# Replacement of the deferred per-engine instruction lists by direct emission from inside five nested engine blocks

A Trainium2 kernel in raw Bass, reviewed for correctness before it was run.

## The reference

~~~python
import jax, jax.numpy as jnp
from jax import lax
import numpy as np
D_MODEL = 2048
BATCH = 1
SEQ = 256
DEPTH = 1
POOL_WINDOWS = (2, 4, 8, 16)
POOL_GROUPS = 4
POOL_WIDTH = D_MODEL // 2
POOL_GROUP_DIM = POOL_WIDTH // POOL_GROUPS
GLA_HEADS = 4
GLA_KEY_DIM = D_MODEL // 2
GLA_VALUE_DIM = D_MODEL
GLA_HEAD_K = GLA_KEY_DIM // GLA_HEADS
GLA_HEAD_V = GLA_VALUE_DIM // GLA_HEADS
GLA_GATE_RANK = 16
GLA_GATE_TAU = 16.0
GLA_CHUNK = 64
D_FF = -(-8 * D_MODEL // (3 * 256)) * 256
N_BRANCHES = 2
EPS = 1e-6
IN_SIZES = (POOL_WIDTH, GLA_KEY_DIM, GLA_KEY_DIM, GLA_VALUE_DIM, GLA_GATE_RANK, GLA_VALUE_DIM, N_BRANCHES * D_MODEL)
D_IN = sum(IN_SIZES)
def rms_norm(x, g):
    xf = x.astype(jnp.float32)
    y = xf * lax.rsqrt(jnp.mean(xf * xf, axis=-1, keepdims=True) + EPS)
    return (y * g.astype(jnp.float32)).astype(x.dtype)
def split_combined(z):
    idx = [int(i) for i in np.cumsum(IN_SIZES)[:-1]]
    return jnp.split(z, idx, axis=-1)
def pool_mixer(p, w_pool, pool_scale):
    B, T, _ = p.shape
    pg = p.reshape(B, T, POOL_GROUPS, POOL_GROUP_DIM).astype(jnp.float32)
    cs = jnp.concatenate([jnp.zeros((B, 1, POOL_GROUPS, POOL_GROUP_DIM), jnp.float32),
                          jnp.cumsum(pg, axis=1)], axis=1)
    pos = jnp.arange(T)
    outs = []
    for g, w in enumerate(POOL_WINDOWS):
        c = cs[:, :, g]
        lo = jnp.maximum(pos + 1 - w, 0)
        win_sum = c[:, 1:] - jnp.take(c, lo, axis=1)
        count = (pos + 1 - lo).astype(jnp.float32)
        outs.append(win_sum / count[None, :, None] - pg[:, :, g])
    d = jnp.stack(outs, axis=2).astype(p.dtype)
    y = jnp.einsum('btgc,gcd->btgd', d, w_pool).reshape(B, T, POOL_WIDTH)
    return y * pool_scale
def gla_chunked(q, k, v, log_a):
    B, T, H, dk = q.shape
    dv = v.shape[-1]
    nC = T // GLA_CHUNK
    C = GLA_CHUNK
    def chunks(t):
        return t.astype(jnp.float32).reshape(B, nC, C, H, t.shape[-1]).transpose(1, 0, 3, 2, 4)
    qc = chunks(q) * (dk ** -0.5)
    kc, vc = chunks(k), chunks(v)
    Gc = jnp.cumsum(chunks(log_a), axis=3)
    mask = jnp.tril(jnp.ones((C, C), dtype=bool))
    def step(S, inp):
        qi, ki, vi, Gi = inp
        o_inter = jnp.einsum('bhik,bhkv->bhiv', qi * jnp.exp(Gi), S)
        diff = Gi[:, :, :, None, :] - Gi[:, :, None, :, :]
        decay = jnp.exp(jnp.where(mask[:, :, None], diff, -jnp.inf))
        A = jnp.einsum('bhik,bhjk,bhijk->bhij', qi, ki, decay)
        o_intra = jnp.einsum('bhij,bhjv->bhiv', A, vi)
        G_last = Gi[:, :, -1]
        k_dec = ki * jnp.exp(G_last[:, :, None] - Gi)
        S_new = jnp.exp(G_last)[..., None] * S + jnp.einsum('bhjk,bhjv->bhkv', k_dec, vi)
        return S_new, o_inter + o_intra
    S0 = jnp.zeros((B, H, dk, dv), jnp.float32)
    _, o = lax.scan(step, S0, (qc, kc, vc, Gc))
    return o.transpose(1, 0, 3, 2, 4).reshape(B, T, H, dv).astype(v.dtype)
def first_inputs(seed: int = 0) -> dict:
    key = jax.random.key(seed)
    ks = jax.random.split(key, 20)
    f32 = jnp.float32
    L = DEPTH
    def nrm(k, shape, fan_in):
        return jax.random.normal(k, shape, f32) * (fan_in ** -0.5)
    def gain(k, shape):
        return 1.0 + 0.05 * jax.random.normal(k, shape, f32)
    return {
        "x": jax.random.normal(ks[0], (BATCH, SEQ, D_MODEL), f32),
        "norm_mix_pre": gain(ks[1], (L, D_MODEL)),
        "w_in": nrm(ks[2], (L, D_MODEL, D_IN), D_MODEL),
        "w_gate_up": nrm(ks[3], (L, GLA_GATE_RANK, GLA_KEY_DIM), GLA_GATE_RANK),
        "b_gate": 0.1 * jax.random.normal(ks[4], (L, GLA_KEY_DIM), f32),
        "w_pool": nrm(ks[5], (L, POOL_GROUPS, POOL_GROUP_DIM, POOL_GROUP_DIM), POOL_GROUP_DIM),
        "pool_scale": gain(ks[6], (L, POOL_WIDTH)),
        "gla_norm": gain(ks[7], (L, GLA_HEAD_V)),
        "w_branch_a": nrm(ks[8], (L, POOL_WIDTH, D_MODEL), POOL_WIDTH),
        "w_branch_b": nrm(ks[9], (L, GLA_VALUE_DIM, D_MODEL), GLA_VALUE_DIM),
        "b_branch_gates": 0.01 * jax.random.normal(ks[10], (L, N_BRANCHES, D_MODEL), f32),
        "w_out": nrm(ks[11], (L, D_MODEL, D_MODEL), D_MODEL),
        "norm_mix_post": gain(ks[12], (L, D_MODEL)),
        "norm_ffn_pre": gain(ks[13], (L, D_MODEL)),
        "w_ffn_gate": nrm(ks[14], (L, D_MODEL, D_FF), D_MODEL),
        "w_ffn_up": nrm(ks[15], (L, D_MODEL, D_FF), D_MODEL),
        "w_ffn_down": nrm(ks[16], (L, D_FF, D_MODEL), D_FF),
        "norm_ffn_post": gain(ks[17], (L, D_MODEL)),
    }
def first_block(x, norm_mix_pre, w_in, w_gate_up, b_gate, w_pool, pool_scale, gla_norm,
              w_branch_a, w_branch_b, b_branch_gates, w_out, norm_mix_post,
              norm_ffn_pre, w_ffn_gate, w_ffn_up, w_ffn_down, norm_ffn_post):
    B, T, _ = x.shape
    for l in range(DEPTH):
        h = rms_norm(x, norm_mix_pre[l])
        z = h @ w_in[l]
        p, q, k, v, g_lr, r, gate_logits = split_combined(z)
        y_a = pool_mixer(p, w_pool[l], pool_scale[l]) @ w_branch_a[l]
        log_a = jax.nn.log_sigmoid((g_lr @ w_gate_up[l] + b_gate[l]).astype(jnp.float32)) / GLA_GATE_TAU
        o = gla_chunked(q.reshape(B, T, GLA_HEADS, GLA_HEAD_K),
                        k.reshape(B, T, GLA_HEADS, GLA_HEAD_K),
                        v.reshape(B, T, GLA_HEADS, GLA_HEAD_V),
                        log_a.reshape(B, T, GLA_HEADS, GLA_HEAD_K))
        o = rms_norm(o, gla_norm[l]).reshape(B, T, GLA_VALUE_DIM) * jax.nn.silu(r)
        y_b = o @ w_branch_b[l]
        gates = jax.nn.sigmoid(gate_logits.reshape(B, T, N_BRANCHES, D_MODEL) + b_branch_gates[l])
        mixed = (gates[:, :, 0] * y_a + gates[:, :, 1] * y_b) @ w_out[l]
        x = x + rms_norm(mixed, norm_mix_post[l])
        h = rms_norm(x, norm_ffn_pre[l])
        f = (jax.nn.silu(h @ w_ffn_gate[l]) * (h @ w_ffn_up[l])) @ w_ffn_down[l]
        x = x + rms_norm(f, norm_ffn_post[l])
    return x
DEPTH_2 = 2
MEM_TOKENS = 256
ROPE_THETA = 10000.0
Q_BLOCK = 128
MLA_HEADS = D_MODEL // 256
QK_NOPE_DIM = 128
QK_ROPE_DIM = 64
QK_HEAD_DIM = QK_NOPE_DIM + QK_ROPE_DIM
V_HEAD_DIM = 128
Q_LORA_RANK = D_MODEL // 4
KV_LORA_RANK = D_MODEL // 8
MLA_WIDTH = MLA_HEADS * V_HEAD_DIM
CONV_WIDTH = D_MODEL // 4
CONV_K = 3
MEM_HEADS = 4
MEM_HEAD_DIM = D_MODEL // 16
MEM_WIDTH = MEM_HEADS * MEM_HEAD_DIM
MIX_WIDTH = MLA_WIDTH + CONV_WIDTH + MEM_WIDTH
IN_SPLITS = (Q_LORA_RANK, KV_LORA_RANK, QK_ROPE_DIM, CONV_WIDTH, CONV_WIDTH, CONV_WIDTH, MEM_WIDTH, MIX_WIDTH)
IN_COLS = Q_LORA_RANK + KV_LORA_RANK + QK_ROPE_DIM + 3 * CONV_WIDTH + MEM_WIDTH + MIX_WIDTH
def rmsnorm(x, g):
    x32 = x.astype(jnp.float32)
    y = x32 * lax.rsqrt(jnp.mean(x32 * x32, axis=-1, keepdims=True) + EPS)
    return (y * g.astype(jnp.float32)).astype(x.dtype)
def rope_tables(positions):
    inv_freq = 1.0 / (ROPE_THETA ** (jnp.arange(0, QK_ROPE_DIM, 2, dtype=jnp.float32) / QK_ROPE_DIM))
    ang = positions.astype(jnp.float32)[..., None] * inv_freq
    return jnp.cos(ang), jnp.sin(ang)
def apply_rope(x, cos, sin):
    half = x.shape[-1] // 2
    x32 = x.astype(jnp.float32)
    x1, x2 = x32[..., :half], x32[..., half:]
    return jnp.concatenate([x1 * cos - x2 * sin, x2 * cos + x1 * sin], axis=-1).astype(x.dtype)
def split_cols(z):
    idx = list(np.cumsum(IN_SPLITS)[:-1])
    return jnp.split(z, idx, axis=-1)
def mla_attention(q, k, v):
    b, s, h, dq = q.shape
    nb = s // Q_BLOCK
    scale = QK_HEAD_DIM ** -0.5
    qb = q.reshape(b, nb, Q_BLOCK, h, dq).transpose(1, 0, 2, 3, 4)
    def block(qi):
        sc = jnp.einsum('bqhd,bkhd->bhqk', qi, k).astype(jnp.float32) * scale
        p = jax.nn.softmax(sc, axis=-1).astype(v.dtype)
        return jnp.einsum('bhqk,bkhd->bqhd', p, v)
    o = lax.map(block, qb)
    return o.transpose(1, 0, 2, 3, 4).reshape(b, s, h * V_HEAD_DIM)
def short_gated_conv(gb, gc, xin, w):
    u = gc * xin
    up = jnp.pad(u, ((0, 0), (1, 1), (0, 0)))
    conv = up[:, :-2] * w[0] + up[:, 1:-1] * w[1] + up[:, 2:] * w[2]
    return gb * conv
def memory_attention(q, mem_n, w_mk, w_mv):
    b, m, _ = mem_n.shape
    mk = (mem_n @ w_mk).reshape(b, m, MEM_HEADS, MEM_HEAD_DIM)
    mv = (mem_n @ w_mv).reshape(b, m, MEM_HEADS, MEM_HEAD_DIM)
    sc = jnp.einsum('bshd,bmhd->bhsm', q, mk).astype(jnp.float32) * (MEM_HEAD_DIM ** -0.5)
    p = jax.nn.softmax(sc, axis=-1).astype(mv.dtype)
    o = jnp.einsum('bhsm,bmhd->bshd', p, mv)
    return o.reshape(b, q.shape[1], MEM_WIDTH)
def second_inputs(seed: int = 0) -> dict:
    key = jax.random.key(seed)
    ks = jax.random.split(key, 16)
    f32 = jnp.float32
    def w(k, shape, fan_in):
        return jax.random.normal(k, shape, f32) * (fan_in ** -0.5)
    def gain(k, shape):
        return 1.0 + 0.02 * jax.random.normal(k, shape, f32)
    x = jax.random.normal(ks[0], (BATCH, SEQ, D_MODEL), f32)
    mem = jax.random.normal(ks[1], (BATCH, MEM_TOKENS, D_MODEL), f32)
    offset = jax.random.randint(ks[2], (BATCH, 1), 0, 4096, dtype=jnp.int32)
    positions = (offset + jnp.arange(SEQ, dtype=jnp.int32)[None, :]).astype(jnp.int32)
    return {
        "x": x,
        "mem": mem,
        "positions": positions,
        "pre_norm_g": gain(ks[3], (DEPTH_2, D_MODEL)),
        "w_in": w(ks[4], (DEPTH_2, D_MODEL, IN_COLS), D_MODEL),
        "q_norm_g": gain(ks[5], (DEPTH_2, Q_LORA_RANK)),
        "w_uq": w(ks[6], (DEPTH_2, Q_LORA_RANK, MLA_HEADS * QK_HEAD_DIM), Q_LORA_RANK),
        "kv_norm_g": gain(ks[7], (DEPTH_2, KV_LORA_RANK)),
        "w_ukv": w(ks[8], (DEPTH_2, KV_LORA_RANK, MLA_HEADS * (QK_NOPE_DIM + V_HEAD_DIM)), KV_LORA_RANK),
        "conv_w": w(ks[9], (DEPTH_2, CONV_K, CONV_WIDTH), CONV_K),
        "mem_norm_g": gain(ks[10], (DEPTH_2, D_MODEL)),
        "w_mk": w(ks[11], (DEPTH_2, D_MODEL, MEM_WIDTH), D_MODEL),
        "w_mv": w(ks[12], (DEPTH_2, D_MODEL, MEM_WIDTH), D_MODEL),
        "w_o": w(ks[13], (DEPTH_2, MIX_WIDTH, D_MODEL), MIX_WIDTH),
        "post_norm_g": gain(ks[14], (DEPTH_2, D_MODEL)),
    }
def second_block(x, mem, positions, pre_norm_g, w_in, q_norm_g, w_uq, kv_norm_g, w_ukv, conv_w,
              mem_norm_g, w_mk, w_mv, w_o, post_norm_g):
    b, s, _ = x.shape
    cos, sin = rope_tables(positions)
    for l in range(DEPTH_2):
        h = rmsnorm(x, pre_norm_g[l])
        z = h @ w_in[l]
        q_lat, kv_lat, k_pe, gb, gc, xin, q_mem, gate = split_cols(z)
        q = (rmsnorm(q_lat, q_norm_g[l]) @ w_uq[l]).reshape(b, s, MLA_HEADS, QK_HEAD_DIM)
        q = jnp.concatenate([q[..., :QK_NOPE_DIM],
                             apply_rope(q[..., QK_NOPE_DIM:], cos[:, :, None, :], sin[:, :, None, :])], axis=-1)
        kv = (rmsnorm(kv_lat, kv_norm_g[l]) @ w_ukv[l]).reshape(b, s, MLA_HEADS, QK_NOPE_DIM + V_HEAD_DIM)
        k_nope, v = kv[..., :QK_NOPE_DIM], kv[..., QK_NOPE_DIM:]
        k_pe = apply_rope(k_pe, cos, sin)
        k = jnp.concatenate([k_nope, jnp.broadcast_to(k_pe[:, :, None, :], (b, s, MLA_HEADS, QK_ROPE_DIM))], axis=-1)
        a_out = mla_attention(q, k, v)
        c_out = short_gated_conv(gb, gc, xin, conv_w[l])
        mem_n = rmsnorm(mem, mem_norm_g[l])
        m_out = memory_attention(q_mem.reshape(b, s, MEM_HEADS, MEM_HEAD_DIM), mem_n, w_mk[l], w_mv[l])
        y = jnp.concatenate([a_out, c_out, m_out], axis=-1) * jax.nn.silu(gate)
        o = y @ w_o[l]
        x = x + rmsnorm(o, post_norm_g[l])
    return x
def setup_inputs(seed=0):
    out = dict(first_inputs(seed))
    for name, value in second_inputs(seed + 1).items():
        if name != "x":
            out[name + "_2"] = value
    return out
def reference(
    x, norm_mix_pre, w_in, w_gate_up, b_gate, w_pool, pool_scale, gla_norm, w_branch_a,
    w_branch_b, b_branch_gates, w_out, norm_mix_post, norm_ffn_pre, w_ffn_gate, w_ffn_up,
    w_ffn_down, norm_ffn_post, mem_2, positions_2, pre_norm_g_2, w_in_2, q_norm_g_2, w_uq_2,
    kv_norm_g_2, w_ukv_2, conv_w_2, mem_norm_g_2, w_mk_2, w_mv_2, w_o_2, post_norm_g_2,
):
    x = first_block(
        x, norm_mix_pre, w_in, w_gate_up, b_gate, w_pool, pool_scale, gla_norm, w_branch_a,
        w_branch_b, b_branch_gates, w_out, norm_mix_post, norm_ffn_pre, w_ffn_gate, w_ffn_up,
        w_ffn_down, norm_ffn_post,
    )
    return second_block(
        x, mem_2, positions_2, pre_norm_g_2, w_in_2, q_norm_g_2, w_uq_2, kv_norm_g_2, w_ukv_2,
        conv_w_2, mem_norm_g_2, w_mk_2, w_mv_2, w_o_2, post_norm_g_2,
    )
_drawn_inputs = setup_inputs
def setup_inputs(seed=0):
    import zlib
    import numpy as np
    out = dict(_drawn_inputs(seed))
    spreads = {}
    factors = {'b_branch_gates': 8.0,
     'q_norm_g_2': 8.0,
     'kv_norm_g_2': 8.0,
     'mem_norm_g_2': 8.0,
     'post_norm_g_2': 3.627}
    for name, (base, spread) in spreads.items():
        noise = np.random.default_rng([zlib.crc32(name.encode()), seed]).standard_normal(out[name].shape)
        drawn = base * np.exp(spread * noise) if base else spread * noise
        out[name] = __import__('jax').numpy.asarray(drawn.astype(out[name].dtype))
    for name, factor in factors.items():
        out[name] = (out[name] * factor).astype(out[name].dtype)
    return out
~~~

## The kernel before

This version passed the check below.

Parts that the change does not touch are left out, as marked.

~~~python
from contextlib import ExitStack
from types import CellType, FunctionType
import numpy as np
import concourse.bass as bass
from concourse import mybir
F32 = mybir.dt.float32
F32R = mybir.dt.float32r
I32 = mybir.dt.int32
ACT = mybir.ActivationFunctionType
ALU = mybir.AluOpType
AX = mybir.AxisListType
T = 256
DM = 2048
KD = DM // 128
DFF = 5632
EPS = 1e-6
NRAW, NSPLIT, AHEAD = 6, 4, 3
LEVELS = (32, 16, 8, 4, 2, 1)
TWO_PI = 6.283185307179586
C_ID, C_M, C_MASK, C_DEC, C_INV = 0, 128, 128 + 896, 128 + 2 * 896, 256 + 2 * 896
C_END = C_INV + 32
GAINS = {}
_at = 0
for _n, _w in (("mix_pre", 16), ("ffn_pre", 16), ("pre0", 16), ("pre1", 16), ("mem0", 16), ("mem1", 16),
               ("q0", 4), ("q1", 4), ("kv0", 2), ("kv1", 2), ("gla", 4), ("pool", 8), ("conv0", 12), ("conv1", 12)):
    GAINS[_n] = (_at, _w)
    _at += _w
G_END = _at
def shape_constants():
    c = np.zeros((128, C_END), np.float32)
    c[:, C_ID:C_ID + 128] = np.eye(128, dtype=np.float32)
    for l, m in enumerate(LEVELS):
        for i in range(128):
            ref = (i // (2 * m)) * 2 * m + m - 1
            lo, hi = (ref + 1, i) if i > ref else (i + 1, ref)
            c[lo:hi + 1, C_M + l * 128 + i] = 1.0 / 16.0
            if i <= ref:
                c[i, C_MASK + l * 128 + ref + 1:C_MASK + l * 128 + ref + 1 + m] = 1.0 / 16.0
    for i in range(128):
        c[(i // 64) * 64:i + 1, C_M + 6 * 128 + i] = 1.0 / 16.0
        c[i, C_MASK + 6 * 128 + i] = 1.0 / 16.0
        c[i + 1:(i // 64) * 64 + 64, C_DEC + i] = 1.0 / 16.0
    inv = 1.0 / (np.float32(10000.0) ** (np.arange(0, 64, 2, dtype=np.float32) / np.float32(64)))
    c[:, C_INV:C_INV + 32] = inv.astype(np.float32)
    pm = np.zeros((256, 4, 256), np.float64)
    for g, w in enumerate((2, 4, 8, 16)):
        for t in range(256):
            lo = max(t + 1 - w, 0)
            pm[lo:t + 1, g, t] = 1.0 / (t + 1 - lo)
            pm[t, g, t] -= 1.0
    pool = pm.astype(np.float32).reshape(2, 128, 1024).transpose(1, 0, 2).reshape(128, 2048)
    return c, np.ascontiguousarray(pool)
def frozen(fn, seen):
    if not isinstance(fn, FunctionType) or not fn.__closure__:
        return fn
    if fn not in seen:
        seen[fn] = fn
        cells = tuple(CellType(frozen(c.cell_contents, seen)) for c in fn.__closure__)
        seen[fn] = FunctionType(fn.__code__, fn.__globals__, fn.__name__, fn.__defaults__, cells)
    return seen[fn]
class Queues:
    def __init__(self, nc, ctx):
        self.nc, self.ctx = nc, ctx
        self.lists = {e: [] for e in ("tensor", "vector", "scalar", "gpsimd", "sync")}
        self.sems, self.count = {}, {}
        self.waited = {e: {} for e in self.lists}
    def sem(self, name):
        if name not in self.sems:
            self.sems[name] = self.ctx.enter_context(self.nc.semaphore(name))
            self.count[name] = 0
        return self.sems[name]
    def put(self, engine, stage, fn, waits, by=1):
        sem = self.sem(stage)
        need = {}
        for w in waits:
            if w is not None:
                need[w[0]] = max(need.get(w[0], 0), w[1])
        for name, value in need.items():
            if self.waited[engine].get(name, 0) < value:
                self.waited[engine][name] = value
                self.lists[engine].append(lambda e, s=self.sems[name], v=value: e.wait_ge(s, v))
        self.count[stage] += by
        fn = frozen(fn, {})
        self.lists[engine].append(lambda e: fn(e).then_inc(sem, by))
        return stage, self.count[stage]
    def pe(self, fn, *waits, stage="pe_bg"):
        return self.put("tensor", stage, fn, waits)
    def dve(self, fn, *waits, stage="dve_bg"):
        return self.put("vector", stage, fn, waits)
    def act(self, fn, *waits, stage="act_bg"):
        return self.put("scalar", stage, fn, waits)
    def pool(self, fn, *waits, stage="pool"):
        return self.put("gpsimd", stage, fn, waits)
    def dma(self, stage, out, in_, *waits):
        return self.put("sync", stage, lambda e: e.dma_start(out, in_), waits, by=16)
class Halves:
    def __init__(self, h, l):
        self.h, self.l, self.ready, self.read = h, l, {}, None
class Group:
    def __init__(self, act, cols, kts, per, fin, gain=None):
        self.act, self.cols, self.kts, self.per, self.fin, self.gain = act, cols, kts, per, fin, gain
        self.n = sum(w for _, w in cols)
        self.renews = ()
def chain(*gens):
    for g in gens:
        yield from g
def build(nc, a, cst, cpool, gains, out):
    with ExitStack() as ctx:
        q = Queues(nc, ctx)
        base = 1152
        def at(name, shape, off, dt=F32):
            return nc.alloc_sbuf_tensor_at(name, shape, dt, offset=base + int(off * 1024))
        ident = at("ident", [128, 128], 0)
        gain = at("gain", [128, G_END], 0.5)
        st = at("st", [128, 256], 1.5)
        junk = at("junk", [128, 512], 2.5)
        cM = at("cM", [128, 896], 4.5)
        cMask = at("cMask", [128, 7, 128], 8)
        cDec = at("cDec", [128, 128], 11.5)
        raw = [at(f"raw{i}", [128, 1024], 12 + 4 * i) for i in range(NRAW)]
        wh = [at(f"wh{i}", [128, 1024], 36 + 4 * i, F32R) for i in range(NSPLIT)]
        wl = [at(f"wl{i}", [128, 1024], 52 + 4 * i, F32R) for i in range(NSPLIT)]
        RA, RB, RC = 68, 100, 132
        def halves(name, nk, off_h, off_l):
            return Halves(at(name + "h", [128, nk, T], off_h, F32R), at(name + "l", [128, nk, T], off_l, F32R))
        pm = [ctx.enter_context(nc.psum_tensor(f"pm{i}", [128, 2, 512], F32)) for i in range(2)]
        pb = {i: ctx.enter_context(nc.psum_tensor(f"pb{i}", [128, 512], F32)) for i in (4, 5, 6, 7)}
        pm_free = [(), ()]
        bank_free = {4: (), 5: (), 6: (), 7: ()}
        busy = set()
        done = {}
        def acquire(*banks):
            for b in banks:
                if b not in busy:
                    busy.add(b)
                    return b
            return None
        def release(b, *tokens):
            bank_free[b] = tokens
            busy.discard(b)
        cols = [0]
        def stat(n):
            cols[0] += n
            return st[:, cols[0] - n:cols[0]]
        gens = []
        def spawn(g):
            gens.append(g)
        def pump():
            for g in list(gens):
                try:
                    next(g)
                except StopIteration:
                    gens.remove(g)
        def until(cond):
            n = 0
            while not cond():
                assert gens and n < 20000, "nothing left to wait for"
                pump()
                n += 1
        def gcol(name, i):
            o = GAINS[name][0] + i
            return gain[:, o:o + 1]
        t_c = [q.dma("d_c0", ident[:, :], cst[:, C_ID:C_ID + 128])]
        def split(ps_view, dst, kt0, n, gname, gi, toks):
            if gname is None:
                h = q.act(lambda e: e.activation(dst.h[:, kt0:kt0 + n, :], ps_view, ACT.Copy), *toks, stage="act_h")
                return q.dve(lambda e: e.tensor_tensor(dst.l[:, kt0:kt0 + n, :], ps_view,
                                                       dst.h[:, kt0:kt0 + n, :].bitcast(F32), ALU.subtract),
                             h, stage="dve_l")
            for j in range(n):
                h = q.act(lambda e, j=j: e.activation(dst.h[:, kt0 + j, :], ps_view[:, j, :], ACT.Copy,
                                                      scale=gcol(gname, gi + j)), *toks, t_gain, stage="act_h")
            for j in range(n):
                l = q.dve(lambda e, j=j: e.scalar_tensor_tensor(
                    dst.l[:, kt0 + j, :], ps_view[:, j, :], gcol(gname, gi + j),
                    dst.h[:, kt0 + j, :].bitcast(F32), ALU.mult, ALU.subtract), h, t_gain, stage="dve_l")
            return l
        def transposes(src, toks, nft, dst, kt0, gname=None, gi=0, free=(), after=None):
            pending = None
            def evacuate(p):
                b, i, n, t = p
                view = pb[b][:, 0:n * T].rearrange("p (n t) -> p n t", t=T)
                l = split(view, dst, kt0 + i, n, gname, gi + i, (t, *free))
                release(b, l)
# ... lines 185 to 280 left out
        def stream(groups):
# ... lines 282 to 287 left out
            for g in groups:
# ... lines 289 to 316 left out
                def finish(g=g, acc=acc, tok=tok, pair=pair):
                    def free_now(*toks):
                        pm_free[pair] = toks
                    yield from g.fin(acc, tok, free_now)
                spawn(finish())
                pair = 1 - pair
# ... lines 323 to 326 left out
        t_x = [q.dma(f"d_x{h}", X0[:, h, :], x_in[:, h, :]) for h in range(2)]
        t_gain = q.dma("d_g", gain[:, :], gains)
        t_M = q.dma("d_cm", cM[:, :], cst[:, C_M:C_M + 896])
        t_M = q.dma("d_cm", cMask[:, :, :].rearrange("p a b -> p (a b)"), cst[:, C_MASK:C_MASK + 896])
        t_M = q.dma("d_cm", cDec[:, :], cst[:, C_DEC:C_DEC + 128])
        neg_half = stat(2)
        t_nh = q.pool(lambda e: e.memset(neg_half, -0.5))
# ... lines 334 to 353 left out
        wpool = at("wpool", [128, 8, T], RC + 24)
        t_pm = q.dma("d_pm", poolM[:, :, :, :].rearrange("p a g t -> p (a g t)"), cpool)
        t_wp = q.dma("d_wp", wpool[:, :, :], a["w_pool"][0].rearrange("g (c p) d -> p (g c) d", p=128))
        paT = halves("paT", 8, RC + 32, RC + 40)
# ... lines 358 to 409 left out
        def fin_g(acc, tok, free_now):
# ... lines 411 to 429 left out
            for i in range(4):
# ... lines 431 to 433 left out
                t1 = q.pe(lambda e, half=half, c=c, b=b: e.matmul(
                    pb[b][:, :], glrT[0:17, half * 128:half * 128 + 128], wgu[:, c * 512:(c + 1) * 512],
                    start=True, stop=True), t, t_wgu, *bank_free[b])
                yield
                lo = la[:, half, c * 512:(c + 1) * 512]
# ... lines 439 to 455 left out
        HV = [at(f"hv{h}", [128, 2, 512], RC + 8 * h) for h in range(4)]
        HQ = [at(f"hq{h}", [128, 2, T], RC + 8 * h + 4) for h in range(4)]
        HK = [at(f"hk{h}", [128, 2, T], RC + 8 * h + 6) for h in range(4)]
        oTp = [halves(f"oT{h}", 4, RC + 8 * h, RC + 8 * h + 4) for h in range(4)]
        class Heads:
            read = None
            ready = {}
            class part:
                def __init__(self, which):
                    self.which = which
                def __getitem__(self, i):
# ... lines 467 to 471 left out
        STG = [at(f"stg{i}", [128, 2, 512], 180 + 4 * i) for i in range(2)]
# ... lines 473 to 476 left out
        AT = at("AT", [128, 2, 128], 192)
        TMP = at("TMP", [128, 7, 128], 193)
        ktm = [at(f"ktm{i}", [128, 2, T], 208.5 + 2 * i) for i in range(2)]
        kexp = at("kexp", [128, 2, T], 212.5)
        E = at("E", [128, 2, 7, T], RB + 16)
# ... lines 482 to 491 left out
        def fin_qk(h):
            def fin(acc, tok, free_now):
                while done["head"] < h - 2 or (s := take4()) is None:
                    yield
                i, f = s
                S = ring4[i]
# ... lines 498 to 505 left out
                def put(ft, c, tr):
                    hin[h, "q" if ft < 2 else "k"] = c
                    last.append(tr)
                yield from copy_transposed(lambda ft, half: S[:, half, ft * 128:(ft + 1) * 128], (t,), 4,
                                           lambda i, n: (HQ if i == 0 else HK)[h][:, :, :], put, free=w)
                ring4_free[s[0]] = (tk, last[-1])
# ... lines 512 to 539 left out
        def head(h):
            while done["head"] != h - 1 or "la" not in done or (4 in busy) or (5 in busy):
                yield
            busy.update((4, 5))
            Q, K, V = HQ[h], HK[h], HV[h]
# ... lines 545 to 547 left out
            for ft in range(2):
                for half in range(2):
                    c0 = h * 256 + ft * 128
                    lhs = la[:, half, c0:c0 + 128]
                    t1 = q.pe(lambda e, lhs=lhs: e.matmul(pb[4][:, :], lhs, cM[:, 0:512], start=True, stop=True),
                              lat, t_M, *fr[4])
                    t2 = q.pe(lambda e, lhs=lhs: e.matmul(pb[5][:, 0:384], lhs, cM[:, 512:896], start=True, stop=True),
                              *fr[5])
                    yield
# ... lines 557 to 564 left out
            def dec(e):
                for half in range(2):
                    ins = e.matmul(pb[4][:, half * T:half * T + T], cDec[:, :], la[:, half, h * 256:h * 256 + 256],
                                   start=True, stop=True)
                return ins
            t1 = q.pe(dec, *fr[4])
# ... lines 571 to 621 left out
            R = ring4[ri]
            for half in range(2):
                tsl = slice(half * 128, half * 128 + 128)
                to = q.pe(lambda e, half=half: e.matmul(pb[4][:, :], AT[:, half, :], V[:, half, :], start=True, stop=False,
                                                        skip_group_check=True), ta, hin[h, "v"], *fr[4])
                for sub in range(2):
                    c = half * 2 + sub
                    rows = slice(sub * 64, sub * 64 + 64)
                    tok64 = slice(c * 64, c * 64 + 64)
                    if c > 0:
                        def inter(e, rows=rows, tok64=tok64):
                            for ft in range(2):
                                ins = e.matmul(pb[4][rows, :], E[:, ft, 6, tok64], Sst[:, ft, :], start=False,
                                               stop=(ft == 1), skip_group_check=True)
                            return ins
                        to = q.pe(inter, ts_)
                        last_s_read = to
                    if c < 3:
                        for ft in range(2):
                            t1 = q.pe(lambda e, half=half, ft=ft, rows=rows: e.matmul(
                                pb[5][:, :], kd[rows, half, ft * 128:ft * 128 + 128], V[rows, half, :],
                                start=True, stop=True), tk, *fr[5])
                            yield
                            if c == 0:
# ... lines 646 to 674 left out
            lastt = []
            yield from transposes(lambda ft, half: R[:, half, ft * 128:(ft + 1) * 128], lambda ft: on, 4, oT_h, 0,
                                  "gla", 0, free=(to,), after=lastt.append)
            ring4_free[ri] = (lastt[-1],)
            for k in range(4):
                oT.ready[h * 4 + k] = oT_h.ready[k]
            done["oT", h] = True
        mixT = halves("mixT", 16, RB, RB + 16)
        BI = [at(f"bi{i}", [128, 512], 196.5 + 2 * i) for i in range(2)]
# ... lines 684 to 687 left out
        def fin_gate(c, br):
            i = bi_n[0] % 2
            bi_n[0] += 1
            def fin(acc, tok, free_now):
# ... lines 692 to 696 left out
                G = ring4[r]
# ... lines 698 to 707 left out
        def fin_branch(c, br):
            def fin(acc, tok, free_now):
# ... lines 710 to 712 left out
                G = ring4[r]
# ... lines 714 to 724 left out
                yield
                yield from transposes(lambda ft, half: G0[:, half, ft * 128:(ft + 1) * 128], lambda ft: (t,), 4, mixT,
                                      4 * c, free=(done["gla_end"],), after=lastt.append)
                ring4_free[r0] = (lastt[-1],)
                done["mix", c] = lastt[-1]
            return fin
        X = at("X", [128, 2, DM], RC)
        WO = at("WO", [128, 2, DM], RC + 16)
        BC = at("BC", [128, DM], RC + 32)
        MEM = at("MEM", [128, 2, DM], RC + 40)
# ... lines 735 to 751 left out
        def residual(tag, WOt, Xt, ssq, xt, dstT, gname, sq_next, rs_next, free, out_dma=False):
# ... lines 753 to 764 left out
            if out_dma:
                o = out.rearrange("b (h p) d -> p (b h) d", p=128)
                for c in range(4):
                    add(c)
                    for half in range(2):
                        done["out"] = q.dma("d_out", o[:, half, c * 512:(c + 1) * 512],
                                            Xt[:, half, c * 512:(c + 1) * 512], txs[c, half])
                return
            lastt = []
            add(0)
            for c in range(4):
                if c < 3:
                    add(c + 1)
                yield from transposes(lambda ft, half: Xt[:, half, (4 * c + ft) * 128:(4 * c + ft + 1) * 128],
                                      lambda ft: (txs[c, 0], txs[c, 1]), 4, dstT, 4 * c, gname, 4 * c, free=free(),
                                      after=lastt.append)
# ... lines 781 to 811 left out
        MST = [at(f"mst{i}", [128, 2, 512], 188 + 4 * i) for i in range(2)]
        def fin_mk(l):
            def fin(acc, tok, free_now):
                while "rsm" not in done:
                    yield
                S = MST[l]
# ... lines 818 to 821 left out
                def put(ft, c, tr):
                    done["mkT", l] = c
                yield from copy_transposed(lambda ft, half: S[:, half, ft * 128:(ft + 1) * 128], (t,), 4,
                                           lambda i, n: mkT[l][:, i:i + n, :], put)
            return fin
# ... lines 827 to 838 left out
        FST = [at(f"fst{i}", [128, 2, 512], RC + 32 + 4 * i) for i in range(2)]
# ... lines 840 to 852 left out
        def fin_fgate(c):
            def fin(acc, tok, free_now):
                while (s := take2(fst_free)) is None or ("rs", "wo1") not in done:
                    yield
                i, f = s
# ... lines 858 to 864 left out
        def fin_fup(c, part, kt0):
            def fin(acc, tok, free_now):
# ... lines 867 to 869 left out
                S = FST[i]
# ... lines 871 to 877 left out
                if kt0 == 0:
                    dst.ready.clear()
                    dst.free = dst.read
                yield from transposes(lambda ft, half: S[:, half, ft * 128:(ft + 1) * 128], lambda ft: (t,), 4, dst, kt0,
                                      free=(dst.free, memT.read, done["xT", "wo1"][1]), after=lastt.append)
                fst_free[i] = (lastt[-1],)
# ... lines 884 to 931 left out
        def rope_tables():
# ... lines 933 to 936 left out
            for h in range(2):
                tp = q.dma("d_pos", posi[:, h:h + 1], a["positions_2"][0:1, h * 128:(h + 1) * 128].rearrange("a p -> p a"), *w)
            tp = q.dma("d_pos", invf[:, :], cst[:, C_INV:C_INV + 32], *w)
            yield
            pf = stat(2)
# ... lines 942 to 947 left out
            big2 = 12582912.0 * 2048.0
            def step(fn):
                nonlocal t
                t = q.dve(fn, t)
            step(lambda e: e.tensor_scalar(n, an, 1.0 / TWO_PI, big, ALU.mult, ALU.add))
            step(lambda e: e.tensor_scalar(n, n, -big, None, ALU.add))
# ... lines 954 to 957 left out
            rest = TWO_PI
            first = True
            for bits in (8, 18, 29, 48):
                c = float(np.floor(rest * 2.0 ** bits + 0.5) / 2.0 ** bits) if bits < 48 else float(np.float32(rest))
# ... lines 962 to 998 left out
        def layer(l):
# ... lines 1000 to 1016 left out
            def fin_ql(acc, tok, free_now):
                while not need_rs() or (s := take_s2()) is None:
                    yield
                i, f = s
                S = S2[i]
# ... lines 1022 to 1028 left out
                lt = []
                yield from transposes(lambda ft, half: S[:, half, ft * 128:(ft + 1) * 128], lambda ft: (t,), 4, qlT, 0,
                                      f"q{l}", 0, free=prior(), after=lt.append)
                s2_free[i] = (lt[-1], w[-1])
            def fin_kv(acc, tok, free_now):
                while not need_rs() or "rope" not in done or (s := take_s2()) is None:
                    yield
                i, f = s
                S = S2[i]
# ... lines 1038 to 1049 left out
                lt = []
                yield from transposes(lambda ft, half: S[:, half, ft * 128:(ft + 1) * 128], lambda ft: (t,), 2, kvT, 0,
                                      f"kv{l}", 0, free=prior(), after=lt.append)
                s2_free[i] = (lt[-1], w[-1], tr)
                def put(ft, c, x):
                    ent["kpe"] = c
                    done["kpd_free"] = x
                yield from copy_transposed(lambda ft, half: kpd[:, half, :], (tr,), 1,
                                           lambda i, n: kpeT[:, :].rearrange("p (o t) -> p o t", o=1), put,
                                           free=(done.get("att_end"),))
            def fin_qm(acc, tok, free_now):
                while not need_rs() or (s := take_s2()) is None:
                    yield
                i, f = s
                S = S2[i]
# ... lines 1065 to 1069 left out
                def put(ft, c, x):
                    ent["qm", ft] = c
                    lt.append(x)
                yield from copy_transposed(lambda ft, half: S[:, half, ft * 128:(ft + 1) * 128], (t,), 4,
                                           lambda i, n: qmT[:, i:i + n, :], put, free=prior())
                s2_free[i] = (lt[-1],)
# ... lines 1076 to 1088 left out
            def attend(lane, scores, keys, v, scale, gate_ap, gate_key, kt, extra):
# ... lines 1090 to 1093 left out
                P, PT = Pt[lane], PTt[lane]
# ... lines 1095 to 1145 left out
                lt = []
                yield from transposes(lambda ft, half: ys[:, half, :], lambda ft: (t8,), 1, yT, kt,
                                      free=(qlT.read, kvT.read), after=lt.append)
                par_p[lane] = lt[-1]
                return t7, t8
            def mem_heads():
                while ("mkT", l) not in done or ("mv", l) not in done:
                    yield
                def one(lane):
                    for h in (lane, lane + 2):
                        hs = slice(h * 128, h * 128 + 128)
                        e7, e8 = yield from attend(
                            lane, [(lambda qh, h=h: qmT[:, h, qh * 128:qh * 128 + 128], mkT[l][:, h, :])],
                            (ent["qm", h], done["mkT", l], done["mv", l]),
# ... lines 1160 to 1162 left out
                        done["gate_free", 3] = e8
                    ent["mem", lane] = True
                spawn(one(0))
                spawn(one(1))
                return
                yield
            def fin_uq(j):
                def fin(acc, tok, free_now):
                    while "rsq" not in ent or done["ropeo_free"] is None or (s := take_s2()) is None:
                        yield
                    ropeo, done["ropeo_free"] = done["ropeo_free"], None
                    i, f = s
                    S = S2[i][:, :, 0:384]
# ... lines 1176 to 1185 left out
                    def put(ft, c, x):
                        ent["qT", 2 * j + ft] = c
                        lt.append(x)
                    yield from copy_transposed(lambda ft, half: S[:, half, ft * 192:ft * 192 + 128], (t,), 2,
                                               lambda i, n: qT[:, 2 * j:2 * j + 2, :], put, free=prior())
                    def put2(ft, c, x):
                        ent["qTr", j] = c
                        done["ropeo_free"] = (x,)
                    yield from copy_transposed(lambda ft, half: rope_o[:, half, :], (tr,), 1,
                                               lambda i, n: qTr[:, j:j + 1, :], put2, free=prior())
                    s2_free[i] = (lt[-1], tr)
                return fin
            def fin_ukv(j):
                def fin(acc, tok, free_now):
                    while "rskv" not in ent or (s := take_s2()) is None:
                        yield
                    while ("mem", 0) not in ent or ("mem", 1) not in ent:
                        yield
                    i, f = s
                    S = S2[i]
# ... lines 1206 to 1219 left out
                    yield
                    yield from copy_transposed(lambda ft, half: S[:, half, ft * 128:ft * 128 + 128], (t,), 2,
                                               lambda i, n: kT[:, 2 * j:2 * j + 2, :], put,
                                               free=(ent["mem_end", 0], ent["mem_end", 1], *prior()))
# ... lines 1224 to 1229 left out
            def heads(lane):
                for h in range(lane, 8, 2):
                    while ent["heads"] <= h or "kpe" not in ent:
                        yield
                    hs = slice((h % 4) * 128, (h % 4) * 128 + 128)
                    r = slice(64 * (h % 2), 64 * (h % 2) + 64)
                    e7, e8 = yield from attend(
                        lane, [(lambda qh, h=h: qT[:, h, qh * 128:qh * 128 + 128], kT[:, h, :]),
                               (lambda qh, h=h, r=r: qTr[r, h // 2, qh * 128:qh * 128 + 128], kpeT[r, :])],
# ... lines 1239 to 1242 left out
                    done["gate_free", h // 4] = e8
                ent["att_done", lane] = True
            uT = at(f"uT{l}", [128, 4, T], 200 + 8 * l)
            cT = at(f"cT{l}", [128, 4, T], 204 + 8 * l)
# ... lines 1247 to 1256 left out
            def fin_xi(acc, tok, free_now):
# ... lines 1258 to 1260 left out
                S = S2[i]
# ... lines 1262 to 1265 left out
                yield
                while ("mem", 0) not in ent or ("mem", 1) not in ent:
                    yield
                lt, cp = [], []
# ... lines 1270 to 1272 left out
                fr = (ent["mem_end", 0], ent["mem_end", 1])
                yield from copy_transposed(lambda ft, half: S[:, half, ft * 128:ft * 128 + 128], (t,), 4,
                                           lambda i, n: uT[:, i:i + n, :], put, free=fr)
                s2_free[i] = (lt[-1],)
# ... lines 1277 to 1320 left out
            def fin_o(c):
                inner = fin_out(c, WO2, BC3, lambda: done["bco", l], sso, f"lay{l}",
                                prior=(lambda: ent["att", 0], lambda: ent["att", 1]))
                def fin(acc, tok, free_now):
                    if c == 0:
                        bcast(("bco", l), BC3, a["post_norm_g_2"][l:l + 1, :], ent["att", 0], ent["att", 1])
                    yield from inner(acc, tok, free_now)
                return fin
            def G(act, w, c0, n, fin, kts, per=2):
# ... lines 1330 to 1347 left out
        k16 = list(range(16))
        def G(act, w, c0, n, fin, kts=k16, per=2, gain=None):
            return Group(act, [(w[:, c0:c0 + n], n)], kts, per, fin, gain)
        groups = [G(hT, w_in, o_p + 512 * c, 512, fin_p(c)) for c in range(2)]
        groups.append(G(hT, w_in, o_g, 16, fin_g, per=16))
        for h in range(4):
            groups.append(Group(hT, [(w_in[:, o_q + 256 * h:o_q + 256 * h + 256], 256),
                                     (w_in[:, o_k + 256 * h:o_k + 256 * h + 256], 256)], k16, 2, fin_qk(h)))
            groups.append(G(hT, w_in, o_v + 512 * h, 512, fin_v(h)))
            groups.append(G(hT, w_in, o_r + 512 * h, 512, fin_r(h)))
        w_a, w_b = a["w_branch_a"][0], a["w_branch_b"][0]
        for c in range(4):
            groups.append(G(hT, w_in, o_gl + 512 * c, 512, fin_gate(c, 0)))
            groups.append(G(hT, w_in, o_gl + 2048 + 512 * c, 512, fin_gate(c, 1)))
            groups.append(G(paT, w_a, 512 * c, 512, fin_branch(c, 0), list(range(8))))
            groups.append(G(oT, w_b, 512 * c, 512, fin_branch(c, 1)))
        mark = groups[-1]
        f0 = mark.fin
        def mark_fin(acc, tok, free_now):
            done["yb"] = tok
            spawn(mem_prep())
            spawn(rope_tables())
            yield from f0(acc, tok, free_now)
        mark.fin = mark_fin
        w_out = a["w_out"][0]
        for c in range(4):
            groups.append(G(mixT, w_out, 512 * c, 512,
                            fin_out(c, WO, BC, lambda: done["bc1"], ssw, "wo1", prior=(lambda: done["X"],))))
        last_out = groups[-1]
        f1 = last_out.fin
        def out_fin(acc, tok, free_now):
            spawn(residual("wo1", WO, X, ssw, lambda: done["X"], x2T, "ffn_pre", ss2, rs2, lambda: (mixT.read,)))
            yield from f1(acc, tok, free_now)
        last_out.fin = out_fin
        for l in range(2):
            groups.append(G(memT, a["w_mk_2"][l], 0, 512, fin_mk(l), gain=f"mem{l}"))
            groups.append(G(memT, a["w_mv_2"][l], 0, 512, fin_mv(l), gain=f"mem{l}"))
        wg, wu, wd = a["w_ffn_gate"][0], a["w_ffn_up"][0], a["w_ffn_down"][0]
        parts = [(0, 3), (3, 3), (6, 3), (9, 2)]
        def gate_up(part):
            c0, n = parts[part]
            return [g for i in range(n) for g in (
                G(x2T, wg, 512 * (c0 + i), 512, fin_fgate(c0 + i)),
                G(x2T, wu, 512 * (c0 + i), 512, fin_fup(c0 + i, part, 4 * i)))]
        def down(part):
            c0, n = parts[part]
            rows = wd[c0 * 512:(c0 + n) * 512, :]
            return [G(fT[part % 2], rows, 512 * c, 512, fin_down(part, c), list(range(4 * n))) for c in range(4)]
        groups += gate_up(0) + gate_up(1) + down(0) + gate_up(2) + down(1) + gate_up(3) + down(2) + down(3)
        last_ffn = groups[-1]
        f2 = last_ffn.fin
        def ffn_fin(acc, tok, free_now):
            spawn(residual("ffn", facc, X, ssf, lambda: None, xT3, "pre0", ss3, rs3, lambda: (x2T.read,)))
            yield from f2(acc, tok, free_now)
            done["prior", 0] = tok
        last_ffn.fin = ffn_fin
        g0, sso0 = layer(0)
        groups += g0
        last_l0 = groups[-1]
        f3 = last_l0.fin
        def l0_fin(acc, tok, free_now):
            spawn(residual("lay0", WO2, X, sso0, lambda: None, xT3, "pre1", ss4, rs4, lambda: (xT3.read,)))
            yield from f3(acc, tok, free_now)
            done["prior", 0] = done["prior", 1] = tok
        last_l0.fin = l0_fin
        last_l0.renews = (xT3, yT, qlT, kvT)
        g1, sso1 = layer(1)
        groups += g1
        last_l1 = groups[-1]
        f4 = last_l1.fin
        def l1_fin(acc, tok, free_now):
            spawn(residual("lay1", WO2, X, sso1, lambda: None, None, None, None, None, None, out_dma=True))
            yield from f4(acc, tok, free_now)
        last_l1.fin = l1_fin
        stream(groups)
        q.lists["sync"].append(lambda e, s=q.sems["d_out"], v=done["out"][1]: e.wait_ge(s, v))
        block = ctx.enter_context(nc.Block())
        lists = q.lists
        @block.sync
        def _(e):
            for f in lists["sync"]:
                f(e)
        @block.gpsimd
        def _(e):
            for f in lists["gpsimd"]:
                f(e)
        @block.scalar
        def _(e):
            for f in lists["scalar"]:
                f(e)
        @block.vector
        def _(e):
            for f in lists["vector"]:
                f(e)
        @block.tensor
        def _(e):
            for f in lists["tensor"]:
                f(e)
_INS = ["x", "w_in", "w_gate_up", "b_gate", "w_pool", "w_branch_a", "w_branch_b", "b_branch_gates", "w_out",
        "norm_mix_post", "w_ffn_gate", "w_ffn_up", "w_ffn_down", "norm_ffn_post", "mem_2", "positions_2", "w_in_2",
        "w_uq_2", "w_ukv_2", "w_mk_2", "w_mv_2", "w_o_2", "post_norm_g_2"]
def layout(inputs):
    cols = {
        "mix_pre": inputs["norm_mix_pre"][0], "ffn_pre": inputs["norm_ffn_pre"][0],
        "pre0": inputs["pre_norm_g_2"][0], "pre1": inputs["pre_norm_g_2"][1],
        "mem0": inputs["mem_norm_g_2"][0], "mem1": inputs["mem_norm_g_2"][1],
        "q0": inputs["q_norm_g_2"][0], "q1": inputs["q_norm_g_2"][1],
        "kv0": inputs["kv_norm_g_2"][0], "kv1": inputs["kv_norm_g_2"][1],
        "gla": inputs["gla_norm"][0], "pool": inputs["pool_scale"][0],
        "conv0": inputs["conv_w_2"][0], "conv1": inputs["conv_w_2"][1],
    }
    return np.ascontiguousarray(np.concatenate([np.asarray(cols[n]).reshape(-1, 128).T for n in GAINS], axis=1))
def kernel(**inputs):
    import concourse.bacc as _bacc
    from concourse.bass_utils import run_bass_kernel_spmd as _run
    nc = _bacc.Bacc("TRN2", target_bir_lowering=False, num_devices=1, dynamic_dma_scratch_size=1024)
    c, pool = shape_constants()
    arrays = {n: np.ascontiguousarray(inputs[n]) for n in _INS}
    arrays["gains"] = layout(inputs)
    arrays["cst"] = c
    arrays["cpool"] = pool
    a, feed = {}, {}
    for n, v in arrays.items():
        feed[f"in_{n}"] = v
        a[n] = nc.dram_tensor(f"in_{n}", v.shape, mybir.dt.from_np(v.dtype), kind="ExternalInput").ap()
    out = nc.dram_tensor("out_0", (1, T, DM), F32, kind="ExternalOutput").ap()
    build(nc, a, a["cst"], a["cpool"], a["gains"], out)
    r = _run(nc, [feed], core_ids=[0])
    return r.results[0]["out_0"]
~~~

## The change

The kernel used to collect one list of closures per engine, snapshot their captured variables with `frozen`, and replay each list in its own engine block at the end. This version opens the block first, nests the five engine bodies so that all five engine handles are live together, and lets `Queues.put` emit each wait and instruction at once. The closures then see the current values of their variables, so the snapshot code can go. Schedule, buffers, semaphore counts and arithmetic are meant to stay as they were.

~~~diff
--- before.py
+++ after.py
@@ -1,6 +1,5 @@
 from contextlib import ExitStack
-from types import CellType, FunctionType
 import numpy as np
 import concourse.bass as bass
 from concourse import mybir
 F32 = mybir.dt.float32
@@ -49,22 +48,13 @@
             pm[lo:t + 1, g, t] = 1.0 / (t + 1 - lo)
             pm[t, g, t] -= 1.0
     pool = pm.astype(np.float32).reshape(2, 128, 1024).transpose(1, 0, 2).reshape(128, 2048)
     return c, np.ascontiguousarray(pool)
-def frozen(fn, seen):
-    if not isinstance(fn, FunctionType) or not fn.__closure__:
-        return fn
-    if fn not in seen:
-        seen[fn] = fn
-        cells = tuple(CellType(frozen(c.cell_contents, seen)) for c in fn.__closure__)
-        seen[fn] = FunctionType(fn.__code__, fn.__globals__, fn.__name__, fn.__defaults__, cells)
-    return seen[fn]
 class Queues:
-    def __init__(self, nc, ctx):
-        self.nc, self.ctx = nc, ctx
-        self.lists = {e: [] for e in ("tensor", "vector", "scalar", "gpsimd", "sync")}
+    def __init__(self, nc, ctx, engines):
+        self.nc, self.ctx, self.engines = nc, ctx, engines
         self.sems, self.count = {}, {}
-        self.waited = {e: {} for e in self.lists}
+        self.waited = {e: {} for e in engines}
     def sem(self, name):
         if name not in self.sems:
             self.sems[name] = self.ctx.enter_context(self.nc.semaphore(name))
             self.count[name] = 0
@@ -77,12 +67,11 @@
                 need[w[0]] = max(need.get(w[0], 0), w[1])
         for name, value in need.items():
             if self.waited[engine].get(name, 0) < value:
                 self.waited[engine][name] = value
-                self.lists[engine].append(lambda e, s=self.sems[name], v=value: e.wait_ge(s, v))
+                self.engines[engine].wait_ge(self.sems[name], value)
         self.count[stage] += by
-        fn = frozen(fn, {})
-        self.lists[engine].append(lambda e: fn(e).then_inc(sem, by))
+        fn(self.engines[engine]).then_inc(sem, by)
         return stage, self.count[stage]
     def pe(self, fn, *waits, stage="pe_bg"):
         return self.put("tensor", stage, fn, waits)
     def dve(self, fn, *waits, stage="dve_bg"):
@@ -105,9 +94,25 @@
     for g in gens:
         yield from g
 def build(nc, a, cst, cpool, gains, out):
     with ExitStack() as ctx:
-        q = Queues(nc, ctx)
+        block = ctx.enter_context(nc.Block())
+        @block.sync
+        def _(sync):
+            @block.gpsimd
+            def _(gpsimd):
+                @block.scalar
+                def _(scalar):
+                    @block.vector
+                    def _(vector):
+                        @block.tensor
+                        def _(tensor):
+                            engines = {"sync": sync, "gpsimd": gpsimd, "scalar": scalar, "vector": vector,
+                                       "tensor": tensor}
+                            program(nc, ctx, engines, a, cst, cpool, gains, out)
+def program(nc, ctx, engines, a, cst, cpool, gains, out):
+    if True:
+        q = Queues(nc, ctx, engines)
         base = 1152
         def at(name, shape, off, dt=F32):
             return nc.alloc_sbuf_tensor_at(name, shape, dt, offset=base + int(off * 1024))
         ident = at("ident", [128, 128], 0)
@@ -1419,31 +1424,10 @@
             spawn(residual("lay1", WO2, X, sso1, lambda: None, None, None, None, None, None, out_dma=True))
             yield from f4(acc, tok, free_now)
         last_l1.fin = l1_fin
         stream(groups)
-        q.lists["sync"].append(lambda e, s=q.sems["d_out"], v=done["out"][1]: e.wait_ge(s, v))
-        block = ctx.enter_context(nc.Block())
-        lists = q.lists
-        @block.sync
-        def _(e):
-            for f in lists["sync"]:
-                f(e)
-        @block.gpsimd
-        def _(e):
-            for f in lists["gpsimd"]:
-                f(e)
-        @block.scalar
-        def _(e):
-            for f in lists["scalar"]:
-                f(e)
-        @block.vector
-        def _(e):
-            for f in lists["vector"]:
-                f(e)
-        @block.tensor
-        def _(e):
-            for f in lists["tensor"]:
-                f(e)
+        sync = engines["sync"]
+        sync.wait_ge(q.sems["d_out"], done["out"][1])
 _INS = ["x", "w_in", "w_gate_up", "b_gate", "w_pool", "w_branch_a", "w_branch_b", "b_branch_gates", "w_out",
         "norm_mix_post", "w_ffn_gate", "w_ffn_up", "w_ffn_down", "norm_ffn_post", "mem_2", "positions_2", "w_in_2",
         "w_uq_2", "w_ukv_2", "w_mk_2", "w_mv_2", "w_o_2", "post_norm_g_2"]
 def layout(inputs):
~~~

## The check

The check is the build for the chip, then a run in the instruction-level simulator with its race detector on. The run must end, and the outputs must be finite and agree with the reference within bounds. The ways it can end:

A. it passes
B. a data race: two accesses to the same memory (SBUF, PSUM or DRAM) that nothing orders, a PSUM bank conflict among them
C. a semaphore race: a wait that different increments can meet, or an increment or clear that is not ordered with a wait and can change what the wait sees
D. deadlock or hang: instructions wait on each other for ever, whether the build finds the cycle, the simulator stops, or the run times out
E. NaN or inf turns up in an output or on the way
F. wrong values: finite, but they differ from the reference by more than the check allows
G. a read of memory that was never written or still holds another tile's data, or an access out of bounds
H. the build refuses the kernel: no space, an operand or instruction that the hardware rules do not allow, or a check of the builder such as low-precision accumulation
I. the chip stops the program with an error

## The review, before the run

The change does not touch the algorithm. The question is whether each engine still receives the same stream, and whether scopes now close in a harmful order.

**Order within an engine.** The old `put` appended a `wait_ge` for each unmet need, then the instruction with `.then_inc(sem, by)`. The new one calls `self.engines[engine].wait_ge(self.sems[name], value)` and then `fn(self.engines[engine]).then_inc(sem, by)`, in the same order under the same `waited` filter. Projected on one engine, the sequence is identical. Multi-instruction bodies such as `dec` and `inter` still return their last matmul, which carries the increment.

**Closures.** `frozen` copied every cell at `put` time, recursing into captured functions. Calling `fn` at `put` time reads those same values. A name bound only later would have raised on `c.cell_contents` in the old version, which passed, so no closure depends on a late binding. Loop variables and `t` in `step` are therefore safe. Cells holding lists or dicts were shared rather than copied, so a lambda reading `done[...]` at emission could differ. The visible lambdas take tensors, slices and numbers; `gcol` and `Heads.part` index fixed layouts.

**Semaphore counts.** `count` and `waited` are updated as before. DMAs still add 16.
- `d_cm` carries three loads and `t_M` keeps the last count, 48, so a wait on it covers all three.
- `d_out` carries 4 × 2 stores, so the final `sync.wait_ge(q.sems["d_out"], done["out"][1])` waits for 128. It runs after `stream(groups)`, so it is last on the sync engine as before.

**Buffers and PSUM.** `pm0`, `pm1` and `pb4` to `pb7` use 2+2+4 = 8 banks. Their order comes from tokens in `pm_free` and `bank_free`, which are passed as waits. SBUF offsets are fixed by `at`. Nothing here changed, so the version that passed with race detection on vouches for reuse, accumulation flags and first writes.

**Scopes.** The block is now entered before the PSUM tensors and semaphores, on the same `ExitStack`. Those scopes therefore close before the block does, the reverse of the old order. No allocation in the kernel follows, so freed PSUM is not handed out again. If leaving a semaphore scope emitted a clear, or if the block's ending took a freed semaphore, that would be a semaphore race or a hang. Nothing shown says that either happens.

**Nested bodies: the place that deserves the least trust.** `@block.sync` contains `@block.gpsimd`, and so on down to `@block.tensor`; `program` runs in the innermost. This needs two things.
- The decorator must call its function at once. If it deferred to block exit, bodies would be registered while others are being run.
- A handle such as `vector` must emit into the vector stream even while the tensor body is innermost. If emission followed one global current body, sync's DMAs would sit where only the tensor engine goes. The first matmul waiting on a load would then never be released, or the build would refuse the kernel.

The change relies on each handle addressing its own engine's stream, which fits independent instruction streams per engine. No shown line closes this point, so it carries most of the remaining risk.

**Names and leftovers.** `program` is resolved at call time, the inner `_` functions shadow harmlessly, and `if True:` only keeps indentation. No visible code still uses `q.lists`, `frozen` or the `types` import.

**Numerics.** The same instructions with the same operands give the same values.

Chances: A 0.62, B 0.03, C 0.07, D 0.12, E 0.01, F 0.02, G 0.03, H 0.09, I 0.01.

Forecast: A.

## The result

The version deadlocked.

~~~text
DeadlockException: Deadlock detected!
simulate(): machine quiescent with 5 timeline(s) still parked — deadlock:
  core 0 I-20328: parked on SemWait { wait: SyncWait { sync_type: semaphore, id: 97, ant_name: Some("barrier_Pool_Activation_PE_DVE_SP_release"), wait_mode: sem_ge_imm, wait_value: Some(1), wait_reg: None }, receive_overhead_ns: 4 }
  core 0 I-20332: parked on SemWait { wait: SyncWait { sync_type: semaphore, id: 97, ant_name: Some("barrier_Pool_Activation_PE_DVE_SP_release"), wait_mode: sem_ge_imm, wait_value: Some(1), wait_reg: None }, receive_overhead_ns: 11 }
  core 0 I-20334: parked on SemWait { wait: SyncWait { sync_type: semaphore, id: 97, ant_name: Some("barrier_Pool_Activation_PE_DVE_SP_release"), wait_mode: sem_ge_imm, wait_value: Some(1), wait_reg: None }, receive_overhead_ns: 0 }
  core 0 I-20336: parked on SemWait { wait: SyncWait { sync_type: semaphore, id: 96, ant_name: Some("barrier_Pool_Activation_PE_DVE_SP_gather"), wait_mode: sem_ge_imm, wait_value: Some(4), wait_reg: None }, receive_overhead_ns: 8 }
  core 0 I-239: parked on SemWait { wait: SyncWait { sync_type: semaphore, id: 100, ant_name: Some("d_c0"), wait_mode: sem_ge_imm, wait_value: Some(16), wait_reg: None }, receive_overhead_ns: 12 }
  Core 0: PE is stuck at I-239 (EventSemaphore, just before kernel.py:203): d_c0 (Sem100) is 0 and must be >= 16. SP I-81 (DMACopy, kernel.py:84) would have added 16, but SP has gone past it and it hasn't run.
  Core 0: DVE is stuck at I-20332 (EventSemaphore, just after kernel.py:767): barrier_Pool_Activation_PE_DVE_SP_release (Sem97) is 0 and must be >= 1. PL I-20337 (EventSemaphore, just after kernel.py:243) would add 4, but comes 1 instruction after I-20336, where PL is stuck.
  Core 0: ACT is stuck at I-20328 (EventSemaphore, just after kernel.py:249): barrier_Pool_Activation_PE_DVE_SP_release (Sem97) is 0 and must be >= 1. PL I-20337 (EventSemaphore, just after kernel.py:243) would add 4, but comes 1 instruction after I-20336, where PL is stuck.
  Core 0: PL is stuck at I-20336 (EventSemaphore, just after kernel.py:243): barrier_Pool_Activation_PE_DVE_SP_gather (Sem96) is 3 and must be >= 4. PE I-20329 (Drain, just after kernel.py:312) would add 1, but comes 10931 instructions after I-239, where PE is stuck.
  Core 0: SP is stuck at I-20334 (EventSemaphore, just after kernel.py:84): barrier_Pool_Activation_PE_DVE_SP_release (Sem97) is 0 and must be >= 1. PL I-20337 (EventSemaphore, just after kernel.py:243) would add 4, but comes 1 instruction after I-20336, where PL is stuck.
~~~

## The repair

A later version passed the same check. Against the failing version:

~~~diff
--- before.py
+++ after.py
@@ -89,32 +89,20 @@
     def __init__(self, act, cols, kts, per, fin, gain=None):
         self.act, self.cols, self.kts, self.per, self.fin, self.gain = act, cols, kts, per, fin, gain
         self.n = sum(w for _, w in cols)
         self.renews = ()
 def chain(*gens):
     for g in gens:
         yield from g
 def build(nc, a, cst, cpool, gains, out):
     with ExitStack() as ctx:
-        block = ctx.enter_context(nc.Block())
-        @block.sync
-        def _(sync):
-            @block.gpsimd
-            def _(gpsimd):
-                @block.scalar
-                def _(scalar):
-                    @block.vector
-                    def _(vector):
-                        @block.tensor
-                        def _(tensor):
-                            engines = {"sync": sync, "gpsimd": gpsimd, "scalar": scalar, "vector": vector,
-                                       "tensor": tensor}
-                            program(nc, ctx, engines, a, cst, cpool, gains, out)
+        engines = {"sync": nc.sync, "gpsimd": nc.gpsimd, "scalar": nc.scalar, "vector": nc.vector, "tensor": nc.tensor}
+        program(nc, ctx, engines, a, cst, cpool, gains, out)
 def program(nc, ctx, engines, a, cst, cpool, gains, out):
     if True:
         q = Queues(nc, ctx, engines)
         base = 1152
         def at(name, shape, off, dt=F32):
             return nc.alloc_sbuf_tensor_at(name, shape, dt, offset=base + int(off * 1024))
         ident = at("ident", [128, 128], 0)
         gain = at("gain", [128, G_END], 0.5)
         st = at("st", [128, 256], 1.5)
~~~

## Why

The fault is the nesting of the five engine bodies. `build` opens `@block.sync`, defines `@block.gpsimd` inside it, and so on down to `@block.tensor`. Only there does it call `program(nc, ctx, engines, a, cst, cpool, gains, out)`. Every instruction of every engine is therefore emitted while the tensor body is innermost. `put` then runs `fn(self.engines[engine]).then_inc(sem, by)` at once, whichever engine it is for. The old version replayed `lists["sync"]` only in the sync body, `lists["vector"]` only in the vector body, and so on, in five sibling bodies.

The tool shows the effect. The first load is `t_c = [q.dma("d_c0", ident[:, :], cst[:, C_ID:C_ID + 128])]`. It would add 16 to `d_c0`. The tool says of it: "SP has gone past it and it hasn't run". The DMA exists as SP I-81, yet SP stands at I-20334, a wait of the five-engine barrier at the end.

SP is also not parked on `sync.wait_ge(q.sems["d_out"], done["out"][1])`, the last call on sync. By the printed lines that wait asks for 4 × 2 × 16 = 128, which cannot have been reached. SP therefore skipped that wait as well.

ACT and DVE are at the barrier too. Their work in `split` waits on PE tokens, directly or through `act_h`, while PE still has 10931 instructions before its Drain. They must have passed their work by in the same way. For Pool the message does not decide how much ran, since its one printed instruction, the memset of `neg_half`, has no wait.

Engine by engine:
- **PE** is the only engine seen inside the work. It waits at I-239 for `d_c0` >= 16. The holder is SP I-81, which comes earlier in the program, but SP is already beyond it.
- **PL** waits at I-20336 for the gather semaphore to reach 4. It is 3, because PE's Drain I-20329 is missing.
- **ACT, DVE and SP** wait for the release that PL I-20337 would give, one instruction after PL's wait.

The root is PE's single wait on an increment that never runs. The other four are held by the closing barrier. The semaphore arithmetic in `Queues` plays no part.

The natural reading is that an instruction goes to the place where code is currently being emitted, which was the tensor body, and that only PE enters that place. The message and the repair fit this. The inside of the block object is not shown, so the exact mechanism stays an inference.

The repair removes the block and its five bodies and sets `engines = {"sync": nc.sync, "gpsimd": nc.gpsimd, "scalar": nc.scalar, "vector": nc.vector, "tensor": nc.tensor}`. Every engine's instructions now go into the same common program, outside any one engine's body. The cure is real: the same waits and increments are kept, and the version passed. `Queues`, the immediate emission and the final `wait_ge` are unchanged, so emitting at once, without `frozen`, was not the fault.

The repair also drops the early entry of the block and its closing order on the `ExitStack`. It does not separate these from the nesting by run. Neither would explain why SP went past a DMA without running it. Keeping the block with five sibling bodies, each emitting only for its own engine, is what the old version did, and that passed.

## On a chip

A chip would most likely hang as well (not run): the built streams lead SP past the load, so PE waits on `d_c0` for ever. This rests on the tool message and on the Trainium skill's page "Debugging Trainium Hangs", which lists an unsatisfiable set of semaphore waits as a cause of hangs.

## The review in hindsight

The review named the cause and chose another letter. Under the place of least trust it wrote that if emission followed one current body, "sync's DMAs would sit where only the tensor engine goes. The first matmul waiting on a load would then never be released". The report shows nearly that: PE parked on `d_c0`, with the load never run. D still got only 0.12.

The step that went wrong is "The change relies on each handle addressing its own engine's stream, which fits independent instruction streams per engine." Separate streams on the chip say nothing about which body an emitted instruction is placed in. The next sentence admits "No shown line closes this point", yet the doubt was settled in favour of a pass.

The diff held the clue. In the version that passed, each body replayed only its own engine's list. No passing line emitted for one engine inside another's body, and the change made that the rule for four engines out of five.

"Projected on one engine, the sequence is identical" is true of the order of calls, but it does not establish that the engine reaches those calls. The findings on closures, counts and numerics are not contradicted, and the repaired version kept that code and passed.

## What to carry to other kernels

When a change moves the point at which instructions are emitted, check where each one is placed and whether its engine ever enters that place, besides the order of calls and the semaphore counts. Do not emit for one engine inside another engine's block body. Use sibling bodies that each emit for their own engine, or emit through the top-level engine handles outside any block body, with the semaphore waits kept; both forms passed here. In a deadlock report, an engine that has "gone past" an increment that did not run is a reason to check where that instruction was placed, besides the counts.
